# A change to a kernel

A Trainium2 kernel in raw Bass. Each change is traced through the code before it is run; then its result is given, and at the end why.

## The inputs

From the reference program:

~~~python
D_MODEL = 1024
BATCH = 1
SEQ = 512
DEPTH = 2
CHUNK = 64
N_MIXERS = 2
EPS = 1e-6
SSD_EXPAND = 2
SSD_D_INNER = SSD_EXPAND * D_MODEL
SSD_HEAD_DIM = 64
SSD_N_HEADS = SSD_D_INNER // SSD_HEAD_DIM
SSD_N_GROUPS = 8
SSD_HEADS_PER_GROUP = SSD_N_HEADS // SSD_N_GROUPS
SSD_D_STATE = 128
SSD_CONV_W = 4
SSD_BC_DIM = SSD_N_GROUPS * SSD_D_STATE
SSD_CONV_DIM = SSD_D_INNER + 2 * SSD_BC_DIM
SSD_IN_DIM = SSD_D_INNER + SSD_CONV_DIM + SSD_N_HEADS
SC_WIDTH = D_MODEL
SC_CONV_W = 3
FFN_HIDDEN = 2816
FFN_CONV_W = 3
N_SSD_LAYERS = (DEPTH + 1) // 2
N_SC_LAYERS = DEPTH // 2
kernel_name = "hybrid_ssd_shortconv_convffn_sandwich"
_drawn_inputs = setup_inputs
def setup_inputs(seed: int = 0) -> dict:
    key = jax.random.key(seed)
    ks = jax.random.split(key, 20)
    f32 = jnp.float32
    nrm = lambda k, shape, s: jax.random.normal(k, shape, f32) * s
    x = jax.random.normal(ks[0], (BATCH, SEQ, D_MODEL), f32)
    gains = lambda k: 1.0 + nrm(k, (DEPTH, D_MODEL), 0.02)
    dt0 = jnp.exp(jax.random.uniform(ks[8], (N_SSD_LAYERS, SSD_N_HEADS), f32,
                                     np.float32(np.log(1e-3)), np.float32(np.log(1e-1))))
    return {
        "x": x,
        "mix_pre_g": gains(ks[1]),
        "mix_post_g": gains(ks[2]),
        "ffn_pre_g": gains(ks[3]),
        "ffn_post_g": gains(ks[4]),
        "ssd_w_in": nrm(ks[5], (N_SSD_LAYERS, D_MODEL, SSD_IN_DIM), D_MODEL ** -0.5),
        "ssd_conv_w": nrm(ks[6], (N_SSD_LAYERS, SSD_CONV_W, SSD_CONV_DIM), SSD_CONV_W ** -0.5),
        "ssd_conv_b": nrm(ks[7], (N_SSD_LAYERS, SSD_CONV_DIM), 0.01),
        "ssd_dt_bias": dt0 + jnp.log(-jnp.expm1(-dt0)),
        "ssd_A_log": jnp.log(jax.random.uniform(ks[9], (N_SSD_LAYERS, SSD_N_HEADS), f32, 1.0, 16.0)),
        "ssd_D": 1.0 + nrm(ks[10], (N_SSD_LAYERS, SSD_N_HEADS), 0.1),
        "ssd_norm_w": 1.0 + nrm(ks[11], (N_SSD_LAYERS, SSD_D_INNER), 0.02),
        "ssd_w_out": nrm(ks[12], (N_SSD_LAYERS, SSD_D_INNER, D_MODEL), SSD_D_INNER ** -0.5),
        "sc_w_in": nrm(ks[13], (N_SC_LAYERS, D_MODEL, 3 * SC_WIDTH), D_MODEL ** -0.5),
        "sc_conv_w": nrm(ks[14], (N_SC_LAYERS, SC_CONV_W, SC_WIDTH), SC_CONV_W ** -0.5),
        "sc_w_out": nrm(ks[15], (N_SC_LAYERS, SC_WIDTH, D_MODEL), SC_WIDTH ** -0.5),
        "ffn_w_up": nrm(ks[16], (DEPTH, D_MODEL, 2 * FFN_HIDDEN), D_MODEL ** -0.5),
        "ffn_conv_w": nrm(ks[17], (DEPTH, FFN_CONV_W, FFN_HIDDEN), FFN_CONV_W ** -0.5),
        "ffn_conv_b": nrm(ks[18], (DEPTH, FFN_HIDDEN), 0.01),
        "ffn_w_down": nrm(ks[19], (DEPTH, FFN_HIDDEN, D_MODEL), FFN_HIDDEN ** -0.5),
    }
def setup_inputs(seed=0):
    import zlib
    import numpy as np
    out = dict(_drawn_inputs(seed))
    spreads = {}
    factors = {'ffn_post_g': 3.155, 'ssd_conv_b': 3.454, 'ffn_conv_b': 6.286}
    for name, (base, spread) in spreads.items():
        noise = np.random.default_rng([zlib.crc32(name.encode()), seed]).standard_normal(out[name].shape)
        drawn = base * np.exp(spread * noise) if base else spread * noise
        out[name] = __import__('jax').numpy.asarray(drawn.astype(out[name].dtype))
    for name, factor in factors.items():
        out[name] = (out[name] * factor).astype(out[name].dtype)
    return out
~~~

## The kernel

This version passes the check below. Parts that the changes do not touch are left out, as marked.

~~~python
from contextlib import ExitStack
import concourse.bass as bass
from concourse import mybir
F32 = mybir.dt.float32
F32R = mybir.dt.float32r
ALU = mybir.AluOpType
ACT = mybir.ActivationFunctionType
P = 128
EPS = 1e-6
KT = 8
def build(nc, x, mix_pre_g, mix_post_g, ffn_pre_g, ffn_post_g, ssd_w_in, ssd_conv_w, ssd_conv_b,
          ssd_dt_bias, ssd_A_log, ssd_D, ssd_norm_w, ssd_w_out, sc_w_in, sc_conv_w, sc_w_out,
          ffn_w_up, ffn_conv_w, ffn_conv_b, ffn_w_down, out):
    _, T, D = x.shape
    C = T // P
    DT = D // P
    DEPTH = mix_pre_g.shape[0]
    INNER = ssd_norm_w.shape[1]
    IT = INNER // P
    HEADS = ssd_D.shape[1]
    GROUPS = 8
    HG = HEADS // GROUPS
    XG = IT // GROUPS
    HX = HG // XG
    HD = P // HX
    STATE = P
    SSD_CW = ssd_conv_w.shape[1]
    CONV_T = ssd_conv_w.shape[2] // P
    W = sc_conv_w.shape[2]
    WT = W // P
    HIDDEN = ffn_conv_b.shape[1]
    FT = HIDDEN // P
    CW = ffn_conv_w.shape[1]
    LATER = T - P
    EXPS = 3 + XG * HX
    HALF_D = D // 2
    assert (T, D, C, DT, DEPTH, IT, FT, HD, CW, SSD_CW) == (512, 1024, 4, 8, 2, 16, 22, 64, 3, 4)
    def col_ssd_w(tap, t):
        return 0, tap * CONV_T + t
    def col_ssd_b(t):
        return 1, t
    GAINS = CONV_T
    def col_gain(which, layer, k):
        return 1, GAINS + which * DEPTH * DT + layer * DT + k
    NORM_W = GAINS + 2 * DEPTH * DT
    MIX_PRE, FFN_PRE = range(2)
    def col_norm_w(t):
        return 1, NORM_W + t
    def col_ffn_w(layer, tap, t):
        return 2 + layer, tap * FT + t
    def col_ffn_b(layer, t):
        return 2, CW * FT + layer * FT + t
    def col_sc_w(tap, t):
        return 3, CW * FT + tap * WT + t
    PAGES = {
# ... lines 56 to 63 left out
    ROWS = {n: max(at + s.shape[0] for at, s in page) for n, page in PAGES.items()}
    N_PAGE1 = len(PAGES[1])
    N_PARAM = sum(len(page) for page in PAGES.values())
# ... lines 67 to 69 left out
    AT_X, AT_B = INNER, 2 * INNER
    AT_C = AT_B + GROUPS * STATE
    AT_DT = AT_C + GROUPS * STATE
    def tall(src, at):
        return src[:, :, at:at + P], "p (k n) -> p k n"
    def flat(src, k):
        return src[k * P:(k + 1) * P, :], None
    SOURCES = []
# ... lines 78 to 81 left out
    U_OUT = len(SOURCES)
    SOURCES += [flat(ssd_w_out[0], k) for k in range(IT)]
    U_UP, U_DOWN = [0, 0], [0, 0]
    for layer in range(DEPTH):
        if layer == 1:
            U_SC = len(SOURCES)
            SOURCES += [tall(w_sc, part * W + i * P) for i in range(WT) for part in (1, 2, 0)]
            U_SCO = len(SOURCES)
# ... lines 90 to 94 left out
    U_END = len(SOURCES)
    GU = 6
    SLOTS = 5
    def slot(u):
        return u % 3 if u < U_OUT else (u - U_OUT) % SLOTS
    def before(u):
        if u < U_OUT + 3:
            return u - 3 if u >= 3 else None
        return u - SLOTS if u >= U_OUT + SLOTS else None
    class Back:
        def __init__(self, nth, unit, groups, banks, tiles, gain, pre):
            self.nth, self.unit, self.groups, self.banks, self.tiles = nth, unit, groups, banks, tiles
            self.gain, self.pre = gain, pre
            self.end = unit + tiles
    LAST = 4
# ... lines 110 to 115 left out
    UP_BANKS = [(6, 7, 0, 1), (0, 1, 2, 3)]
    SC_BANKS = (2, 3, 4, 5, 6, 7)
    AHEAD = 3
    LAG = 2
    acs_dram = nc.dram_tensor("acs_dram", [HEADS, T], F32, kind="Internal").ap()
    ctx = ExitStack()
    with ctx:
        def sb(name, shape, dt=F32, stack=ctx):
            return stack.enter_context(nc.sbuf_tensor(name, shape, dt))
        def sem(name):
            return ctx.enter_context(nc.semaphore(name))
        bank = [ctx.enter_context(nc.psum_tensor(f"bank{n}", [P, 512], F32)) for n in range(8)]
        x_tok = sb("x_tok", [P, C, D])
# ... lines 129 to 136 left out
        def col(n, per=1):
            at = small_at[0]
            small_at[0] = at + n * per
            assert small_at[0] <= P
            return small[:, at:at + n * per].rearrange("p (n c) -> p n c", n=n) if per > 1 else small[:, at:at + n]
        ones, eps, unread, q_tok = col(1), col(1), col(1 + DEPTH), col(C)
        sums, rest_sum, root, r_post = col(4, 2 * C), col(4, C), col(4, C), col(4, C)
# ... lines 144 to 156 left out
            square, total = sb("square", [P, 2, T], stack=ssd), sb("total", [P, T], stack=ssd)
# ... lines 158 to 181 left out
                scaled = sb("scaled", [P, 2, D], stack=at_boundary)
# ... lines 183 to 189 left out
        acs_stored, acs_landed, g_landed, out_stored = (sem(n) for n in ("acs_stored", "acs_landed", "g_landed", "out_stored"))
        w_hi_done, w_lo_done, unit_done = sem("w_hi_done"), sem("w_lo_done"), sem("unit_done")
        consts_done, x_squared, r_tok_root, r_tok_done = (sem(n) for n in ("consts_done", "x_squared", "r_tok_root", "r_tok_done"))
        xn_ready, xn_turned, page1_turned, pages_turned, par1_done, par_done = (
            sem(n) for n in ("xn_ready", "xn_turned", "page1_turned", "pages_turned", "par1_done", "par_done"))
        pair_done, wdt_split, dt_row_mm, dt_row_done = (sem(n) for n in ("pair_done", "wdt_split", "dt_row_mm", "dt_row_done"))
        dt_mm, dt_act, dt_vec, acs_mm, acs_row_done, acs_tok_done, pads_done = (
            sem(n) for n in ("dt_mm", "dt_act", "dt_vec", "acs_mm", "acs_row_done", "acs_tok_done", "pads_done"))
        h0_hi_done, h0_lo_done = sem("h0_hi_done"), sem("h0_lo_done")
        evicted, seg_done, exps_done, conv_step, silu_done = (
            sem(n) for n in ("evicted", "seg_done", "exps_done", "conv_step", "silu_done"))
        cb_turned, b_tok_done, mask_step, scan_done = (sem(n) for n in ("cb_turned", "b_tok_done", "mask_step", "scan_done"))
        x_tok_turned, xdt_done, states_mm, prev0_done, state_step = (
            sem(n) for n in ("x_tok_turned", "xdt_done", "states_mm", "prev0_done", "state_step"))
        y_mm, y_step, y_hi_done, y_lo_done = (sem(n) for n in ("y_mm", "y_step", "y_hi_done", "y_lo_done"))
        squared, summed, y_sum_mm, q_done = (sem(n) for n in ("squared", "summed", "y_sum_mm", "q_done"))
        proj_done, sq_done, rest_done, root_done, scaled_done, r_post_done, x_done = (
            sem(n) for n in ("proj_done", "sq_done", "rest_done", "root_done", "scaled_done", "r_post_done", "x_done"))
        x_sq_done, x_turned, hi_done, lo_done = (sem(n) for n in ("x_sq_done", "x_turned", "hi_done", "lo_done"))
        pre_root, pre_done, row_mm, row_done, row2_done = (sem(n) for n in ("pre_root", "pre_done", "row_mm", "row_done", "row2_done"))
        gate_in, side_in, acc_done, tap_done, act_done, gated_done, hid_hi_done, hid_lo_done = (
            sem(n) for n in ("gate_in", "side_in", "acc_done", "tap_done", "act_done", "gated_done", "hid_hi_done", "hid_lo_done"))
        def one(page_col):
            return par[:, page_col[0], page_col[1]:page_col[1] + 1]
        HID0 = [0, FT, FT + WT]
        GROUP_BANKS = (6, 7, 0, 1, 0, 1)
        block = ctx.enter_context(nc.Block())
        @block.sync
        def _(sp):
            def load(u):
                src, view = SOURCES[u]
                if u >= 2:
                    sp.wait_ge(w_lo_done, u - 1)
                dst = w_raw[:, u % 2, :]
                sp.dma_start(dst.rearrange(view, n=P) if view else dst, src).then_inc(raw_landed[u % 2], 16)
            def load_gain(b):
                if b.nth == 0:
                    sp.wait_ge(y_lo_done, IT)
                else:
                    sp.wait_ge(scaled_done, 8 * b.nth)
                sp.dma_start(g_row[:], b.gain.partition_broadcast(P)).then_inc(g_landed, 16)
            for c in range(C):
                sp.dma_start(x_tok[:, c, :], x[0, c * P:(c + 1) * P, :]).then_inc(x_landed[c], 16)
            for at, src in PAGES[1]:
                sp.dma_start(pages[at:at + src.shape[0], 1, :], src).then_inc(page1_landed, 16)
            sp.dma_start(wdt_raw[:], w_in[:, :, AT_DT:AT_DT + HEADS]).then_inc(wdt_landed, 16)
            load(0)
            sp.dma_start(a_log_b[:], ssd_A_log[0].partition_broadcast(P)).then_inc(small_landed, 16)
            sp.dma_start(dt_bias_b[:], ssd_dt_bias[0].partition_broadcast(P)).then_inc(small_landed, 16)
            load(1)
            for n in (0, 2, 3):
                for at, src in PAGES[n]:
                    sp.dma_start(pages[at:at + src.shape[0], n, :], src).then_inc(params_landed, 16)
            sp.dma_start(d_b[:], ssd_D[0].partition_broadcast(P)).then_inc(small_landed, 16)
            for g in range(GROUPS):
                for u in range(GU * g, GU * g + GU):
                    if u >= 2:
                        load(u)
                    if u == GU * g + (2 if g else 4):
                        if g == 0:
                            sp.wait_ge(acs_stored, 16)
                        else:
                            sp.wait_ge(exps_done, EXPS * g)
                        sp.dma_start(acs_b[:], acs_dram[g * HG:(g + 1) * HG, :].partition_broadcast(P)).then_inc(acs_landed, 16)
            for b in back:
                first = {0: U_OUT, 1: U_UP[0], 2: U_SC, 3: U_UP[1]}[b.nth]
                for u in range(first, b.end):
                    load(u)
                    if u == b.end - LAST - 2:
                        load_gain(b)
            for c in range(C):
                for half in range(2):
                    sp.wait_ge(x_done, 8 * 3 + 2 * c + half + 1)
                    cols = slice(half * HALF_D, (half + 1) * HALF_D)
                    sp.dma_start(out[0, c * P:(c + 1) * P, cols], x_tok[:, c, cols]).then_inc(out_stored, 16)
            sp.wait_ge(out_stored, 16 * 2 * C)
        @block.gpsimd
        def _(pool):
            pool.memset(eps[:], EPS).then_inc(consts_done, 1)
            pool.memset(ident[:], 1.0).then_inc(consts_done, 1)
            pool.memset(tri[:], 1.0).then_inc(consts_done, 1)
            pool.wait_ge(consts_done, 3)
            pool.affine_select(out=ident[:], in_=ident[:], compare_op=ALU.is_equal, fill=0.0, base=0,
                               pattern=[[-1, P]], channel_multiplier=1).then_inc(consts_done, 1)
            pool.affine_select(out=tri[:], in_=tri[:], compare_op=ALU.is_ge, fill=0.0, base=0,
                               pattern=[[1, P]], channel_multiplier=-1).then_inc(consts_done, 1)
            pool.memset(ones[:], 1.0).then_inc(consts_done, 1)
            pool.wait_ge(consts_done, 5)
            pool.tensor_tensor(pair[:], ident[:, 0:HEADS], ident[:, HEADS:2 * HEADS], ALU.add).then_inc(pair_done, 1)
            pool.memset(total[:], 0.0).then_inc(summed, 1)
            for n in range(IT - 1):
                pool.wait_ge(squared, n + 1)
                pool.wait_ge(summed, n + 1)
                pool.tensor_tensor(total[:], total[:], square[:, n % 2, :], ALU.add).then_inc(summed, 1)
        @block.scalar
        def _(act):
            split_at = [0]
            def splits_to(end):
                for u in range(split_at[0], min(end, U_END)):
                    act.wait_ge(raw_landed[u % 2], 16 * (u // 2 + 1))
                    if before(u) is not None:
                        act.wait_ge(unit_done, before(u) + 1)
                    elif u == U_OUT + 3:
                        act.wait_ge(seg_done, GROUPS)
                    elif u == U_OUT + 4:
                        act.wait_ge(scan_done, GROUPS)
                    nc.scalar.activation(w_hi[slot(u)][:], w_raw[:, u % 2, :], ACT.Copy).then_inc(w_hi_done, 1)
                    split_at[0] = u + 1
            act.wait_ge(consts_done, 1)
            nc.scalar.activation(unread[:, 0:1], eps[:], ACT.Sqrt)
            for c in range(C):
                act.wait_ge(x_landed[c], 16)
                nc.scalar.activation(xn_tok[:, c, :], x_tok[:, c, :], ACT.Square, accum_out=sum_sq[:, c:c + 1]).then_inc(x_squared, 1)
                act.wait_ge(x_squared, c + 1)
                nc.scalar.activation(r_tok[:, c:c + 1], sum_sq[:, c:c + 1], ACT.Sqrt, bias=eps[:], scale=1.0 / D).then_inc(r_tok_root, 1)
# ... lines 305 to 324 left out
            act.wait_ge(par_done, 1)
            def conv_in(g, f, page_tile, split=True):
                act.wait_ge(unit_done, GU * g + f + 1)
                if f >= 2:
                    act.wait_ge(conv_step, 12 * g + (f - 1) * (SSD_CW - 1))
                u = bank[GROUP_BANKS[f]][:]
                nc.scalar.copy(pad[:, f % 2, SSD_CW - 1:SSD_CW - 1 + T], u)
                nc.scalar.activation(feat[:, f, :], u, ACT.Identity, bias=one(col_ssd_b(page_tile)),
                                     scale=one(col_ssd_w(SSD_CW - 1, page_tile))).then_inc(evicted, 1)
                if split:
                    splits_to(GU * g + f + 4)
            def conv_out(g, f):
                act.wait_ge(conv_step, 12 * g + (f + 1) * (SSD_CW - 1))
                nc.scalar.activation(feat[:, f, :], feat[:, f, :], ACT.Silu).then_inc(silu_done, 1)
# ... lines 339 to 351 left out
            def exps(g):
                act.wait_ge(seg_done, g + 1)
                nc.scalar.activation(mask[:], mask[:], ACT.Exp).then_inc(exps_done, 1)
                nc.scalar.activation(decay[:], decay[:], ACT.Exp).then_inc(exps_done, 1)
                nc.scalar.activation(c_decay[:], acs_b[:].rearrange("p h (c l) -> p h c l", l=P)[:, :, 0:C - 1, P - 1],
                                     ACT.Exp).then_inc(exps_done, 1)
            def exps_row(g):
                if g:
                    act.wait_ge(y_step, 8 * (g - 1) + 7)
                for j in range(XG):
                    for h in range(HX):
                        rows = slice(h * HD, (h + 1) * HD)
                        nc.scalar.activation(e_row[rows, j, :], acs_b[rows, j * HX + h, P:], ACT.Exp).then_inc(exps_done, 1)
            for g in range(GROUPS):
# ... lines 366 to 379 left out
                act.wait_ge(cb_turned, 2 * g + 2)
                nc.scalar.copy(b_tok[:], bank[3][:, 0:LATER]).then_inc(b_tok_done, 1)
                if g == 0:
                    exps_row(g)
# ... lines 384 to 391 left out
                for j in range(XG):
# ... lines 393 to 395 left out
                    if n >= 2:
                        act.wait_ge(summed, n)
                    nc.scalar.activation(square[:, n % 2, :], feat[:, 2 + j, :], ACT.Square).then_inc(squared, 1)
                if g < GROUPS - 1:
                    conv_in(g + 1, 1, CONV_T - GROUPS + g + 1)
                    exps_row(g + 1)
            x_sums_so_far = [0]
            def post_sum(b, c, half):
                if 2 * c + half < 7:
                    act.wait_ge(proj_done, 7 * b.nth + 2 * c + half + 1)
                else:
                    act.wait_ge(unit_done, b.end)
                at = 2 * c + half
                if x_sums_so_far[0]:
# ... lines 410 to 422 left out
            def pre_sum(b, c):
                act.wait_ge(x_done, 8 * b.nth + 2 * c + 2)
                if x_sums_so_far[0]:
                    act.wait_ge(x_sq_done, x_sums_so_far[0])
                x_sums_so_far[0] += 1
                nc.scalar.activation(r_row[:].rearrange("p a t -> p (a t)"), x_tok[:, c, :], ACT.Square,
                                     accum_out=x_sums[:, b.nth, c:c + 1]).then_inc(x_sq_done, 1)
            def high(b, c):
                for q in range(2):
                    act.wait_ge(x_turned, 8 * b.nth + 2 * c + q + 1)
                    for i in range(4):
                        k = 4 * q + i
                        last = nc.scalar.activation(h_hi[:, k, c * P:(c + 1) * P], bank[b.banks[c][q]][:, i * P:(i + 1) * P],
                                                    ACT.Copy, scale=one(col_gain(*b.pre, k)))
                    last.then_inc(hi_done, 1)
# ... lines 438 to 466 left out
            def ffn_up(layer, t):
                u, n = U_UP[layer] + 2 * t, HID0[2 * layer] + t
                act.wait_ge(gate_in, n + 1)
                nc.scalar.activation(acc[:], cpad[:, CW - 1:CW - 1 + T], ACT.Identity, bias=one(col_ffn_b(layer, t)),
                                     scale=one(col_ffn_w(layer, CW - 1, t))).then_inc(acc_done, 1)
                splits_to(u + 4)
                act.wait_ge(tap_done, 2 * n + 2)
                nc.scalar.activation(acc[:], acc[:], ACT.Silu).then_inc(act_done, 1)
                splits_to(u + 5)
                act.wait_ge(gated_done, n + 1)
                nc.scalar.activation(hid_hi[:, t, :], gated[:], ACT.Copy).then_inc(hid_hi_done, 1)
            def sc_in(i):
                u, n = U_SC + 3 * i, HID0[1] + i
                splits_to(u + 4)
                act.wait_ge(gate_in, n + 1)
                nc.scalar.activation(acc[:], cpad[:, CW - 1:CW - 1 + T], ACT.Copy, scale=one(col_sc_w(CW - 1, i))).then_inc(acc_done, 1)
                splits_to(u + 6)
                act.wait_ge(gated_done, n + 1)
                nc.scalar.activation(hid_hi[:, i, :], gated[:], ACT.Copy).then_inc(hid_hi_done, 1)
# ... lines 486 to 502 left out
        def _(dve):
            split_at = [0]
            def splits_to(end):
                for u in range(split_at[0], min(end, U_END)):
                    dve.wait_ge(w_hi_done, u + 1)
                    nc.vector.tensor_tensor(w_lo[slot(u)][:], w_raw[:, u % 2, :], w_hi[slot(u)][:].bitcast(F32),
                                            ALU.subtract).then_inc(w_lo_done, 1)
                    split_at[0] = u + 1
# ... lines 511 to 520 left out
            for k in range(DT):
                dve.wait_ge(h0_hi_done, k + 1)
                nc.vector.scalar_tensor_tensor(out=h_lo[:, k, :], in0=bank[k % 6][:], scalar=one(col_gain(MIX_PRE, 0, k)),
                                               in1=h_hi[:, k, :].bitcast(F32), op0=ALU.mult, op1=ALU.subtract).then_inc(h0_lo_done, 1)
                if k == 1:
                    splits_to(1)
            splits_to(3)
            def conv(g, f, page_tile, split=True):
                dve.wait_ge(evicted, GU * g + f + 1)
                for tap in range(SSD_CW - 1):
                    if tap:
                        dve.wait_ge(conv_step, 12 * g + 3 * f + tap)
                    nc.vector.scalar_tensor_tensor(out=feat[:, f, :], in0=pad[:, f % 2, tap:tap + T],
                                                   scalar=one(col_ssd_w(tap, page_tile)), in1=feat[:, f, :],
                                                   op0=ALU.mult, op1=ALU.add).then_inc(conv_step, 1)
                if split:
                    splits_to(GU * g + f + 4)
# ... lines 538 to 540 left out
            nc.vector.tensor_tensor(dt_u[:].rearrange(per_c, c=C), bank[4][:, 0:C * HEADS].rearrange(per_c, c=C),
                                    dt_bias_b[:].unsqueeze(1).to_broadcast([P, C, HEADS]), ALU.add).then_inc(dt_vec, 1)
            for h in range(HX):
                nc.vector.tensor_copy(d_col[h * HD:(h + 1) * HD, :], d_b[h * HD:(h + 1) * HD, :].rearrange("p (t h) -> p h t", h=HX)[:, h, :])
            conv(0, 0, CONV_T - 2 * GROUPS, split=False)
            dve.wait_ge(dt_act, 4)
            nc.vector.scalar_tensor_tensor(out=dt_tok[:].rearrange("p c h -> p (c h)"), in0=dt_u[:], scalar=0.0, in1=dt_e[:],
                                           op0=ALU.max, op1=ALU.add).then_inc(dt_vec, 1)
            dve.wait_ge(dt_vec, 2)
            nc.vector.scalar_tensor_tensor(out=a_tok[:].rearrange(per_c, c=C), in0=dt_tok[:], scalar=-1.0,
                                           in1=a_log_b[:].unsqueeze(1).to_broadcast([P, C, HEADS]),
                                           op0=ALU.mult, op1=ALU.mult).then_inc(dt_vec, 1)
            splits_to(4)
            dve.wait_ge(acs_mm, 2)
# ... lines 555 to 557 left out
            def segments(g):
                dve.wait_ge(acs_landed, 16 * (g + 1))
                if g:
                    dve.wait_ge(scan_done, g)
                nc.vector.tensor_tensor(decay[:], acs_b[:].rearrange("p h (c l) -> p h c l", l=P)[:, :, 0:C - 1, P - 1],
                                        acs_tok[:, 0:C - 1, g * HG:(g + 1) * HG].rearrange("p c h -> p h c"), ALU.subtract)
                for h in range(HG):
                    for c in range(C):
                        span = slice(c * P, (c + 1) * P)
                        last = nc.vector.tensor_scalar(mask[:, h, span], acs_b[:, h, span], acs_tok[:, c, g * HG + h:g * HG + h + 1],
                                                       0.0, ALU.subtract, ALU.min)
                last.then_inc(seg_done, 1)
            def by_head(ap):
                return ap.rearrange("p (h e) -> p h e", e=HD)
            for g in range(GROUPS):
# ... lines 573 to 580 left out
                nc.vector.tensor_tensor(cbm[:].rearrange("p (c l) -> p c l", l=P), bank[2][:].rearrange("p (c l) -> p c l", l=P),
                                        tri[:].unsqueeze(1).to_broadcast([P, C, P]), ALU.mult).then_inc(mask_step, 1)
                for j in range(XG):
                    dve.wait_ge(x_tok_turned, XG * g + j + 1)
                    nc.vector.tensor_tensor(
                        xdt[:, :, j * P:(j + 1) * P].rearrange("p c (h e) -> p c h e", e=HD),
                        bank[4 + j][:].rearrange("p (c h e) -> p c h e", c=C, e=HD),
                        dt_tok[:, :, g * HG + j * HX:g * HG + (j + 1) * HX].unsqueeze(3).to_broadcast([P, C, HX, HD]),
                        ALU.mult).then_inc(xdt_done, 1)
                dve.wait_ge(xdt_done, 3 * g + 2)
                dve.wait_ge(exps_done, EXPS * g + 3)
                nc.vector.tensor_tensor(
                    xdd[:].rearrange("p c (h e) -> p c h e", e=HD),
                    xdt[:, 0:C - 1, :].rearrange("p c (h e) -> p c h e", e=HD),
                    decay[:].rearrange("p h c -> p c h").unsqueeze(3).to_broadcast([P, C - 1, HG, HD]),
                    ALU.mult).then_inc(xdt_done, 1)
                dve.wait_ge(mask_step, 2 * g + 1)
                dve.wait_ge(exps_done, EXPS * g + 3)
                nc.vector.tensor_tensor(mask[:], mask[:], cbm[:].unsqueeze(1).to_broadcast([P, HG, T]), ALU.mult).then_inc(mask_step, 1)
                splits_to(GU * g + 4 + 4)
                dve.wait_ge(states_mm, 2 * g + 2)
                dve.wait_ge(prev0_done, g + 1)
                for c in range(1, C - 1):
                    if c > 1:
                        dve.wait_ge(state_step, 4 * g + 2 * (c - 1))
                    nc.vector.tensor_tensor(by_head(prev[:, c, :]), by_head(prev[:, c - 1, :]),
                                            c_decay[:, :, c:c + 1].to_broadcast([P, HG, HD]), ALU.mult).then_inc(state_step, 1)
                    dve.wait_ge(state_step, 4 * g + 2 * (c - 1) + 1)
                    nc.vector.tensor_tensor(prev[:, c, :], prev[:, c, :],
                                            bank[6 + c // 2][:, c % 2 * HG * HD:(c % 2 + 1) * HG * HD], ALU.add).then_inc(state_step, 1)
                splits_to(GU * g + 5 + 4)
                if g < GROUPS - 1:
# ... lines 613 to 615 left out
                for j in range(XG):
                    at = 8 * g + 4 * j
                    dve.wait_ge(y_mm, XG * g + j + 1)
                    nc.vector.tensor_tensor(e_row[:, j, :], e_row[:, j, :], bank[2 + j][:, P:], ALU.mult).then_inc(y_step, 1)
                    nc.vector.scalar_tensor_tensor(out=feat[:, 2 + j, :], in0=feat[:, 2 + j, :],
                                                   scalar=d_col[:, g * XG + j:g * XG + j + 1], in1=bank[4 + j][:],
                                                   op0=ALU.mult, op1=ALU.add).then_inc(y_step, 1)
                    dve.wait_ge(y_step, at + 2)
                    nc.vector.tensor_tensor(feat[:, 2 + j, P:], feat[:, 2 + j, P:], e_row[:, j, :], ALU.add).then_inc(y_step, 1)
                    dve.wait_ge(y_step, at + 3)
                    nc.vector.tensor_tensor(feat[:, 2 + j, :], feat[:, 2 + j, :], z_act[:, j, :], ALU.mult).then_inc(y_step, 1)
                for j in range(XG):
                    n = XG * g + j
                    dve.wait_ge(y_hi_done, n + 1)
                    nc.vector.scalar_tensor_tensor(out=y_lo[:, n, :], in0=feat[:, 2 + j, :],
                                                   scalar=one(col_norm_w(n)), in1=y_hi[:, n, :].bitcast(F32),
                                                   op0=ALU.mult, op1=ALU.subtract).then_inc(y_lo_done, 1)
                if g < GROUPS - 1:
                    splits_to(GU * (g + 1) + 4)
            def scale(b, c, half):
                at = 8 * b.nth + 2 * c + half
                cols = slice(half * HALF_D, (half + 1) * HALF_D)
                if c == 0 and half == 0:
                    dve.wait_ge(g_landed, 16 * (b.nth + 1))
                dve.wait_ge(sq_done, at + 1)
                nc.vector.tensor_tensor(scaled[:, c % 2, cols], bank[b.banks[c][half]][:], g_row[:, cols], ALU.mult).then_inc(scaled_done, 1)
            def residual(b, c):
                dve.wait_ge(root_done, C * b.nth + c + 1)
                nc.vector.reciprocal(r_post[:, b.nth, c:c + 1], root[:, b.nth, c:c + 1]).then_inc(r_post_done, 1)
                dve.wait_ge(scaled_done, 8 * b.nth + 2 * c + 2)
                dve.wait_ge(r_post_done, C * b.nth + c + 1)
                for half in range(2):
                    cols = slice(half * HALF_D, (half + 1) * HALF_D)
                    nc.vector.scalar_tensor_tensor(out=x_tok[:, c, cols], in0=scaled[:, c % 2, cols], scalar=r_post[:, b.nth, c:c + 1],
                                                   in1=x_tok[:, c, cols], op0=ALU.mult, op1=ALU.add).then_inc(x_done, 1)
            def low(b, c):
                for q in range(2):
                    dve.wait_ge(hi_done, 8 * b.nth + 2 * c + q + 1)
                    for i in range(4):
                        k, cols = 4 * q + i, slice(c * P, (c + 1) * P)
                        last = nc.vector.scalar_tensor_tensor(out=h_lo[:, k, cols], in0=bank[b.banks[c][q]][:, i * P:(i + 1) * P],
                                                              scalar=one(col_gain(*b.pre, k)), in1=h_hi[:, k, cols].bitcast(F32),
                                                              op0=ALU.mult, op1=ALU.subtract)
                    last.then_inc(lo_done, 1)
            def boundary(b):
                splits_to(b.end + 1)
                scale(b, 0, 0)
                scale(b, 0, 1)
                residual(b, 0)
                scale(b, 1, 0)
                scale(b, 1, 1)
                residual(b, 1)
                if b.pre:
# ... lines 669 to 686 left out
                dve.wait_ge(row_done, b.nth + 1)
            def taps(n, cols):
                dve.wait_ge(acc_done, n + 1)
                for tap in range(CW - 1):
                    if tap:
                        dve.wait_ge(tap_done, 2 * n + tap)
                    nc.vector.scalar_tensor_tensor(out=acc[:], in0=cpad[:, tap:tap + T], scalar=one(cols(tap)), in1=acc[:],
                                                   op0=ALU.mult, op1=ALU.add).then_inc(tap_done, 1)
            def low_hidden(n, t):
                dve.wait_ge(hid_hi_done, n + 1)
                nc.vector.tensor_tensor(hid_lo[:, t, :], gated[:], hid_hi[:, t, :].bitcast(F32), ALU.subtract).then_inc(hid_lo_done, 1)
            sides = [0]
            def ffn_up(layer, t):
                u, n = U_UP[layer] + 2 * t, HID0[2 * layer] + t
                banks = [UP_BANKS[layer][2 * (t % 2) + half] for half in range(2)]
                dve.wait_ge(unit_done, u + 1)
                nc.vector.tensor_tensor(cpad[:, CW - 1:CW - 1 + T], bank[banks[0]][:], r_row[:, 0, :], ALU.mult).then_inc(gate_in, 1)
                splits_to(u + 4)
                taps(n, lambda tap: col_ffn_w(layer, tap, t))
                dve.wait_ge(unit_done, u + 2)
                nc.vector.tensor_tensor(side[:], bank[banks[1]][:], r_row[:, 0, :], ALU.mult).then_inc(side_in, 1)
                sides[0] += 1
                splits_to(u + 5)
                dve.wait_ge(side_in, sides[0])
                dve.wait_ge(act_done, HID0[layer] + t + 1 if layer == 0 else FT + t + 1)
                nc.vector.tensor_tensor(gated[:], side[:], acc[:], ALU.mult).then_inc(gated_done, 1)
                low_hidden(n, t)
            def sc_in(i):
                u, n = U_SC + 3 * i, HID0[1] + i
                banks = [SC_BANKS[3 * (i % 2) + part] for part in range(3)]
                dve.wait_ge(unit_done, u + 1)
                nc.vector.tensor_tensor(side[:], bank[banks[0]][:], r_row[:, 1, :], ALU.mult).then_inc(side_in, 1)
                sides[0] += 1
                splits_to(u + 4)
                dve.wait_ge(side_in, sides[0])
                dve.wait_ge(unit_done, u + 2)
                nc.vector.tensor_tensor(cpad[:, CW - 1:CW - 1 + T], side[:], bank[banks[1]][:], ALU.mult).then_inc(gate_in, 1)
                splits_to(u + 5)
                taps(n, lambda tap: col_sc_w(tap, i))
                dve.wait_ge(unit_done, u + 3)
                nc.vector.tensor_tensor(side[:], bank[banks[2]][:], r_row[:, 0, :], ALU.mult).then_inc(side_in, 1)
                sides[0] += 1
                splits_to(u + 6)
                dve.wait_ge(side_in, sides[0])
                dve.wait_ge(tap_done, 2 * n + 2)
                nc.vector.tensor_tensor(gated[:], side[:], acc[:], ALU.mult).then_inc(gated_done, 1)
                low_hidden(n, i)
            def clear_pad(n):
                nc.vector.memset(cpad[:, 0:CW - 1], 0.0).then_inc(pads_done, 1)
                dve.wait_ge(pads_done, n)
# ... lines 737 to 741 left out
            clear_pad(3)
            nc.vector.tensor_tensor(r_row[:, 1, :], r_row[:, 0, :], r_row[:, 0, :], ALU.mult).then_inc(row2_done, 1)
            dve.wait_ge(row2_done, 1)
            for i in range(WT):
# ... lines 746 to 752 left out
        def _(pe):
            def three(dst, wh, wl, xh, xl, start, stop):
                nc.tensor.matmul(dst, wh, xh, start=start, stop=False)
                nc.tensor.matmul(dst, wl, xh, start=False, stop=False)
                return nc.tensor.matmul(dst, wh, xl, start=False, stop=stop)
            def keep_warm(n, spare):
                for _ in range(n):
                    nc.tensor.matmul(bank[spare][:, 0:P], tri[:], ident[:], start=True, stop=True)
            def unit(u, dst, behind={}):
                pe.wait_ge(w_lo_done, u + 1)
                hi, lo = w_hi[slot(u)], w_lo[slot(u)]
                for k in range(KT):
                    cols = slice(k * P, (k + 1) * P)
                    last = three(dst, hi[:, cols], lo[:, cols], h_hi[:, k, :], h_lo[:, k, :], k == 0, k == KT - 1)
                    if k in behind:
                        behind[k]()
                last.then_inc(unit_done, 1)
            def half_unit(u, b, dst, part):
                if part == 0:
                    pe.wait_ge(w_lo_done, u + 1)
                hi, lo = w_hi[slot(u)], w_lo[slot(u)]
                span = slice(2 * part * P, 2 * (part + 1) * P)
                for k in range(KT):
                    if u == b.end and k % 4 == 0:
                        pe.wait_ge(lo_done, 8 * b.nth + 4 * part + 2 + k // 4 + 1)
                    cols = slice(k * P, (k + 1) * P)
                    last = three(dst[:, span], hi[:, cols], lo[:, cols], h_hi[:, k, span], h_lo[:, k, span], k == 0, k == KT - 1)
                if part:
                    last.then_inc(unit_done, 1)
            def turn(b, c):
                for q in range(2):
                    pe.wait_ge(x_done, 8 * b.nth + 2 * c + q + 1)
                    for i in range(4):
                        k = 4 * q + i
                        last = nc.tensor.transpose(bank[b.banks[c][q]][:, i * P:(i + 1) * P], x_tok[:, c, k * P:(k + 1) * P], ident[:])
                    last.then_inc(x_turned, 1)
# ... lines 789 to 819 left out
            def enter(b, banks):
                for n in range(AHEAD):
                    if n == AHEAD - 1:
                        turn(b, 3)
                    half_unit(b.end + n, b, bank[banks[n]], 0)
                for n in range(AHEAD):
                    half_unit(b.end + n, b, bank[banks[n]], 1)
                pe.wait_ge(pre_done, b.nth + 1)
                for c in range(C):
                    last = nc.tensor.transpose(bank[b.banks[3][0]][:, c * P:(c + 1) * P],
                                               r_pre_tok[:, b.nth, c:c + 1].to_broadcast([P, P]), ident[:])
                last.then_inc(row_mm, 1)
            def turn_xn(k, c):
                return nc.tensor.transpose(bank[k % 6][:, c * P:(c + 1) * P], xn_tok[:, c, k * P:(k + 1) * P], ident[:])
            pe.wait_ge(consts_done, 5)
            keep_warm(10, 7)
            for c in range(C):
# ... lines 837 to 841 left out
                if c == 1:
                    pe.wait_ge(page1_landed, 16 * N_PAGE1)
                    nc.tensor.transpose(bank[6][:, 0:ROWS[1]], pages[0:ROWS[1], 1, :], ident[0:ROWS[1], 0:ROWS[1]]).then_inc(page1_turned, 1)
                if c == 0:
                    keep_warm(4, 7)
            def turn_dt():
                pe.wait_ge(pair_done, 1)
                for c in range(C):
                    last = nc.tensor.matmul(bank[4][:, c * HEADS:(c + 1) * HEADS], dt_row[:, c * P:(c + 1) * P], pair[0:2 * HEADS, :],
                                            start=True, stop=True)
                last.then_inc(dt_mm, 1)
            def turn_pages():
                pe.wait_ge(params_landed, 16 * (N_PARAM - N_PAGE1))
                for n in (0, 2, 3):
                    last = nc.tensor.transpose(bank[5][:, n * P:n * P + ROWS[n]], pages[0:ROWS[n], n, :], ident[0:ROWS[n], 0:ROWS[n]])
                last.then_inc(pages_turned, 1)
            def turn_acs():
                pe.wait_ge(dt_vec, 3)
                for c in range(C):
                    last = nc.tensor.matmul(bank[2][0:HEADS, c * P:(c + 1) * P], a_tok[:, c * HEADS:(c + 1) * HEADS], tri[:],
                                            start=True, stop=True)
                last.then_inc(acs_mm, 1)
                nc.tensor.matmul(bank[3][:, 0:C * HEADS], tri[:], a_tok[:], start=True, stop=True).then_inc(acs_mm, 1)
            pe.wait_ge(wdt_split, 2)
            hi, lo = w_hi[slot(0)], w_lo[slot(0)]
# ... lines 867 to 931 left out
                last.then_inc(scan_done, 1)
                pe.wait_ge(prev0_done, g + 1)
                pe.wait_ge(state_step, 4 * (g + 1))
                for j in range(XG):
                    for c in range(1, C):
                        last = nc.tensor.matmul(bank[2 + j][:, c * P:(c + 1) * P], prev[:, c - 1, j * P:(j + 1) * P],
                                                feat[:, 1, c * P:(c + 1) * P], start=True, stop=True)
                    last.then_inc(y_mm, 1)
                if g < GROUPS - 1:
                    unit(u + GU, bank[GROUP_BANKS[0]][:])
                    unit(u + GU + 1, bank[GROUP_BANKS[1]][:])
            def y_landed(k):
                pe.wait_ge(y_lo_done, k + 1)
            def z_taken():
                pe.wait_ge(evicted, GU * GROUPS)
            def y_taken():
                pe.wait_ge(y_step, 8 * (GROUPS - 1) + 6)
            def sum_y():
                pe.wait_ge(summed, IT)
                for c in range(C):
                    nc.tensor.matmul(bank[5][:, c:c + 1], total[:, c * P:(c + 1) * P], ones[:], start=c == 0, stop=False)
                pe.wait_ge(squared, IT)
                for c in range(C):
                    last = nc.tensor.matmul(bank[5][:, c:c + 1], square[:, (IT - 1) % 2, c * P:(c + 1) * P], ones[:],
                                            start=False, stop=c == C - 1)
                last.then_inc(y_sum_mm, 1)
            def q_taken():
                pe.wait_ge(q_done, 1)
            def y_out():
                y_taken()
                sum_y()
            project(back[0], y_hi, y_lo, y_landed, {1: z_taken, 2: y_taken}, {(3, 0): y_out, (3, 1): q_taken})
            def up(layer):
                b = back[2 * layer]
                banks = UP_BANKS[layer]
                enter(b, banks)
                for n in range(AHEAD, 2 * FT):
                    t = n // 2
                    if t >= 2:
                        if n % 2 == 0:
                            pe.wait_ge(gate_in, HID0[2 * layer] + t - 1)
                        else:
                            pe.wait_ge(side_in, (0, FT + 2 * WT)[layer] + t - 1)
                    unit(U_UP[layer] + n, bank[banks[n % 4]][:])
            def hid_landed(first):
                def wait(k):
                    pe.wait_ge(hid_lo_done, first + k + 1)
                return wait
            def taken(gates, sides):
                def wait():
                    pe.wait_ge(gate_in, gates)
                    pe.wait_ge(side_in, sides)
                return wait
# ... lines 985 to 987 left out
            for n in range(AHEAD, 3 * WT):
                i, part = n // 3, n % 3
                if i >= 2:
                    if part == 1:
                        pe.wait_ge(gate_in, HID0[1] + i - 1)
                    else:
                        pe.wait_ge(side_in, FT + 2 * (i - 2) + (1 if part == 0 else 2))
                unit(U_SC + n, bank[SC_BANKS[n % 6]][:])
            g1, s1 = HID0[1], FT
# ... lines 997 to 1002 left out
_INS = ["x", "mix_pre_g", "mix_post_g", "ffn_pre_g", "ffn_post_g", "ssd_w_in", "ssd_conv_w", "ssd_conv_b", "ssd_dt_bias",
        "ssd_A_log", "ssd_D", "ssd_norm_w", "ssd_w_out", "sc_w_in", "sc_conv_w", "sc_w_out", "ffn_w_up", "ffn_conv_w",
        "ffn_conv_b", "ffn_w_down"]
def kernel(**inputs):
# ... lines 1007 to 1011 left out
    for name in _INS:
        a = np.ascontiguousarray(inputs[name])
        arrays[f"in_{name}"] = a
        args.append(nc.dram_tensor(f"in_{name}", a.shape, mybir.dt.from_np(a.dtype), kind="ExternalInput").ap())
    args.append(nc.dram_tensor("out_0", inputs["x"].shape, F32, kind="ExternalOutput").ap())
# ... lines 1017 to 1020 left out
~~~

## The check

Each version is built for the chip and then run in the instruction-level simulator with its race detector on. The run must end, and the outputs must be finite and agree with the reference within bounds. A version can fail by a data race, a semaphore race, a deadlock, NaN or inf, wrong values, a read of memory that it has not written, or a refusal by the build. The simulator fills memory that was never written with NaN and refuses most reads of bytes that still belong to an earlier tile.

## Change 1, to the kernel above

~~~diff
--- before.py
+++ after.py
@@ -205,6 +205,7 @@
         squared, summed, y_sum_mm, q_done = (sem(n) for n in ("squared", "summed", "y_sum_mm", "q_done"))
         proj_done, sq_done, rest_done, root_done, scaled_done, r_post_done, x_done = (
             sem(n) for n in ("proj_done", "sq_done", "rest_done", "root_done", "scaled_done", "r_post_done", "x_done"))
+        quarter_scaled, x_quarter_done = sem("quarter_scaled"), sem("x_quarter_done")
         x_sq_done, x_turned, hi_done, lo_done = (sem(n) for n in ("x_sq_done", "x_turned", "hi_done", "lo_done"))
         pre_root, pre_done, row_mm, row_done, row2_done = (sem(n) for n in ("pre_root", "pre_done", "row_mm", "row_done", "row2_done"))
         gate_in, side_in, acc_done, tap_done, act_done, gated_done, hid_hi_done, hid_lo_done = (
@@ -257,12 +258,18 @@
                     load(u)
                     if u == b.end - LAST - 2:
                         load_gain(b)
-            for c in range(C):
+            for c in range(C - 1):
                 for half in range(2):
                     sp.wait_ge(x_done, 8 * 3 + 2 * c + half + 1)
                     cols = slice(half * HALF_D, (half + 1) * HALF_D)
                     sp.dma_start(out[0, c * P:(c + 1) * P, cols], x_tok[:, c, cols]).then_inc(out_stored, 16)
-            sp.wait_ge(out_stored, 16 * 2 * C)
+            sp.wait_ge(x_done, 8 * 3 + 2 * C - 1)
+            sp.dma_start(out[0, LATER:T, HALF_D:D], x_tok[:, C - 1, HALF_D:D]).then_inc(out_stored, 16)
+            sp.wait_ge(x_quarter_done, 1)
+            sp.dma_start(out[0, LATER:T, 0:D // 4], x_tok[:, C - 1, 0:D // 4]).then_inc(out_stored, 16)
+            sp.wait_ge(x_done, 8 * 3 + 2 * C)
+            sp.dma_start(out[0, LATER:T, D // 4:HALF_D], x_tok[:, C - 1, D // 4:HALF_D]).then_inc(out_stored, 16)
+            sp.wait_ge(out_stored, 16 * (2 * C + 1))
         @block.gpsimd
         def _(pool):
             pool.memset(eps[:], EPS).then_inc(consts_done, 1)
@@ -277,10 +284,16 @@
             pool.wait_ge(consts_done, 5)
             pool.tensor_tensor(pair[:], ident[:, 0:HEADS], ident[:, HEADS:2 * HEADS], ALU.add).then_inc(pair_done, 1)
             pool.memset(total[:], 0.0).then_inc(summed, 1)
-            for n in range(IT - 1):
+            for n in range(IT):
                 pool.wait_ge(squared, n + 1)
                 pool.wait_ge(summed, n + 1)
                 pool.tensor_tensor(total[:], total[:], square[:, n % 2, :], ALU.add).then_inc(summed, 1)
+            pool.wait_ge(scaled_done, 8 * 3 + 2 * C - 1)
+            pool.wait_ge(r_post_done, C * 3 + C)
+            quarter = scaled[:, (C - 1) % 2, 0:D // 4]
+            pool.tensor_scalar(quarter, quarter, r_post[:, 3, C - 1:C], None, ALU.mult).then_inc(quarter_scaled, 1)
+            pool.wait_ge(quarter_scaled, 1)
+            pool.tensor_tensor(x_tok[:, C - 1, 0:D // 4], x_tok[:, C - 1, 0:D // 4], quarter, ALU.add).then_inc(x_quarter_done, 1)
         @block.scalar
         def _(act):
             split_at = [0]
@@ -644,10 +657,10 @@
                 nc.vector.reciprocal(r_post[:, b.nth, c:c + 1], root[:, b.nth, c:c + 1]).then_inc(r_post_done, 1)
                 dve.wait_ge(scaled_done, 8 * b.nth + 2 * c + 2)
                 dve.wait_ge(r_post_done, C * b.nth + c + 1)
-                for half in range(2):
-                    cols = slice(half * HALF_D, (half + 1) * HALF_D)
-                    nc.vector.scalar_tensor_tensor(out=x_tok[:, c, cols], in0=scaled[:, c % 2, cols], scalar=r_post[:, b.nth, c:c + 1],
-                                                   in1=x_tok[:, c, cols], op0=ALU.mult, op1=ALU.add).then_inc(x_done, 1)
+                parts = [(HALF_D, D), (D // 4, HALF_D)] if b.pre is None and c == C - 1 else [(0, HALF_D), (HALF_D, D)]
+                for at, end in parts:
+                    nc.vector.scalar_tensor_tensor(out=x_tok[:, c, at:end], in0=scaled[:, c % 2, at:end], scalar=r_post[:, b.nth, c:c + 1],
+                                                   in1=x_tok[:, c, at:end], op0=ALU.mult, op1=ALU.add).then_inc(x_done, 1)
             def low(b, c):
                 for q in range(2):
                     dve.wait_ge(hi_done, 8 * b.nth + 2 * c + q + 1)
@@ -947,13 +960,9 @@
             def y_taken():
                 pe.wait_ge(y_step, 8 * (GROUPS - 1) + 6)
             def sum_y():
-                pe.wait_ge(summed, IT)
+                pe.wait_ge(summed, IT + 1)
                 for c in range(C):
-                    nc.tensor.matmul(bank[5][:, c:c + 1], total[:, c * P:(c + 1) * P], ones[:], start=c == 0, stop=False)
-                pe.wait_ge(squared, IT)
-                for c in range(C):
-                    last = nc.tensor.matmul(bank[5][:, c:c + 1], square[:, (IT - 1) % 2, c * P:(c + 1) * P], ones[:],
-                                            start=False, stop=c == C - 1)
+                    last = nc.tensor.matmul(bank[5][:, c:c + 1], total[:, c * P:(c + 1) * P], ones[:], start=True, stop=True)
                 last.then_inc(y_sum_mm, 1)
             def q_taken():
                 pe.wait_ge(q_done, 1)
~~~

### Trace

1. Hunks in order.
 - Names: two new semaphores, `quarter_scaled` and `x_quarter_done`.
 - Sync: stores for chunks 0 to 2 stay in the loop. Chunk 3 becomes three stores (columns 512:1024, 0:256, 256:512). The final wait becomes `16 * (2 * C + 1)`.
 - GpSimd sum: the `total` loop grows from 15 to 16 trips, over `square`, `total`, `squared` and `summed`.
 - GpSimd tail: waits on `scaled_done` and `r_post_done`, an in-place multiply on `scaled[:, 1, 0:256]`, then an add into `x_tok[:, 3, 0:256]`.
 - Vector `residual`: for `b.pre is None and c == C - 1` the two parts are 512:1024 and 256:512.
 - Tensor `sum_y`: waits `summed` at 17, drops the `squared` wait and the four matmuls on `square`, and the remaining four into `bank[5]` become start and stop each.

2. Does the `total` loop count correctly? `memset(total)` takes `summed` to 1. Trip n=0 waits `squared` 1 and `summed` 1, adds slot 0, and gives 2. Trip n=7 waits 8 and 8, adds slot 1, and gives 9. Trip n=15 waits 16 and 16, adds slot 1, and gives 17. `sum_y` waits `IT + 1` = 17, so all sixteen squares are in `total`. No wait exceeds what is produced.

3. Can ScalarE overwrite a `square` slot before it is added? It waits `act.wait_ge(summed, n)` for n >= 2. Tile n reuses the slot of n-2, whose add raises `summed` to exactly n. For n=15, value 15 comes from add 13. Slot 1 of tile 15 has no later writer in the printed loop, so the sixteenth add reads a stable slot.

4. The removed `pe.wait_ge(squared, IT)` guarded only the removed reads of `square`. Could later tenants of those bytes have relied on TensorE as the last reader? `square` and `total` sit on the `ssd` stack, so their bytes can be reused, and the allocations are partly left out. The new read by GpSimd completes before `summed` reaches 17, which TensorE awaits before `y_sum_mm`. Anything formerly ordered after the TensorE read of `square` through `y_sum_mm` is therefore also after the GpSimd read. A tenant not so ordered would already have collided with the old TensorE reads of `total` and `square`. The chain `summed` to `sum_y` carries the ordering.

5. What do four starts in one bank do to `bank[5]`? The Trainium skill's PSUM page says that a first matmul clears the written bits of the whole bank in its quadrants, but not the data, and overwrites its own columns. Column c=0 is complete before c=1 clears bits, and no matmul returns to column 0. The values remain. An open group in bank 5 would have been hurt already by the old `start=c == 0`; the four are contiguous on TensorE, so nothing can open between them. `turn_dt` builds `bank[4]` the same way, with disjoint columns each started. The operands are still `total` as 128 stationary columns and `ones` as one moving column. `y_taken` in `y_out` still precedes, waiting `y_step` 62, which covers the vector read of bank 5 in group 7 (j=1, sixth step).

6. Values: the sum over partitions of the total over sixteen tiles equals the former fifteen plus the last. Only fp32 rounding order changes.

7. GpSimd tail, `scaled_done`. Boundary 3 counts from 24. `scale(b, c, half)` uses `at` = 24 + 2c + half, and `sq_done` waits follow that order. Chunk 3 half 0 is the 31st increment. The wait is 8*3 + 2*4 - 1 = 31, so columns 0:512 of slot 1 are written. Part of `boundary` is left out; the later calls are taken in the order that the `scaled_done` and `sq_done` numbers imply. All printed increments come from VectorE, so no other increment can satisfy it.

8. `r_post_done`: `residual` increments once per chunk, so chunk 3 of boundary 3 is number 16. The GpSimd wait is `C * 3 + C` = 16. The pointer scalar `r_post[:, 3, 3:4]` is [P, 1] fp32 in SBUF and already written.

9. Does the in-place write to `scaled[:, 1, 0:256]` collide with VectorE? `scale(3, 1)` writes 512:1024, and the two residual parts read 512:1024 and 256:512. All are disjoint from 0:256. The older read by chunk 1's residual stands before the 31st `scaled_done` on the strict FIFO vector queue, and the scale itself overwrote those bytes. This rests on `b.pre` being None for the last boundary; the construction of `back` is left out, but `if b.pre:` and `col_gain(*b.pre, k)` fit that. Had it been another empty value, VectorE would still take 0:512 and clash.

10. `x_tok[:, 3, 0:256]`: its previous writer is boundary 2's residual, earlier on VectorE. Its readers at boundary 2 are the ScalarE `pre_sum` and the TensorE `turn`. The last TensorE row transpose waits `pre_done`, and VectorE waits `row_done` before going on. The `scaled_done` wait passes that history to GpSimd. VectorE touched the same bytes under this history before the change.

11. GpSimd legality: `tensor_scalar` and `tensor_tensor` have SBUF operands only, so the no-PSUM rule is kept. The argument order matches the vector call `tensor_scalar(mask..., acs_tok..., 0.0, ALU.subtract, ALU.min)`, with None as second scalar. The add reads what the multiply wrote, and `pool.wait_ge(quarter_scaled, 1)` lies between. The skill's GPSIMD page asks for such a wait when cores read each other's partitions; here each core reads its own, and the wait is present anyway.

12. Sync stores. Chunk 2 ends at `x_done` 30. Wait 31 is the first residual part of chunk 3, 512:1024, and the store takes those columns. `x_quarter_done` 1 follows the GpSimd add, and the store takes 0:256. Wait 32 is the second part, 256:512, and the store matches. Columns 0:1024 are covered once. There are six plus three stores, so 9*16 = 144, equal to the final wait. Boundaries 0 to 2 keep their two parts and `x_done` numbering.

13. Deadlock: GpSimd has no later duty anyone needs besides `x_quarter_done`. VectorE waits for nothing from the tail. The sixteenth add needs ScalarE's last square, which depends only on earlier adds.

14. Weighing: no printed line yields a race, a miscount or a stale read. The riskiest access is the GpSimd update of `x_tok[:, 3, 0:256]` beside VectorE's residual; the `parts` line makes the ranges disjoint, and the waits at 31 and 16 close its inputs. The residual doubts are the unseen `b.pre` value and the builder's acceptance of `tensor_scalar` with a None second scalar on GpSimd. A pass is forecast.

Verdict before the run: it passes the check (chance of passing: 87 in 100).

### Result

The version passed the check. It also gave the right result on a Trainium2 chip.

## Why change 1 passed

A near version was refused by the build:

~~~text
ValueError: I-628: Engine Pool is invalid for TensorScalarPtr instruction. Must be DVE. A scalar_tensor_tensor runs only on the Vector engine (DVE), and the compiler refuses the program. Use nc.vector.scalar_tensor_tensor
  line 1024, in kernel: build(nc, *args)
  line 273, in build: @block.gpsimd
  line 293, in _: pool.scalar_tensor_tensor(out=x_tok[:, C - 1, 0:D // 4], in0=scaled[:, (C - 1) % 2, 0:D // 4], scalar=r_post[:, 3, C - 1:C],
~~~

From that version to this one:

~~~diff
--- before.py
+++ after.py
@@ -206,5 +206,5 @@
         proj_done, sq_done, rest_done, root_done, scaled_done, r_post_done, x_done = (
             sem(n) for n in ("proj_done", "sq_done", "rest_done", "root_done", "scaled_done", "r_post_done", "x_done"))
-        x_quarter_done = sem("x_quarter_done")
+        quarter_scaled, x_quarter_done = sem("quarter_scaled"), sem("x_quarter_done")
         x_sq_done, x_turned, hi_done, lo_done = (sem(n) for n in ("x_sq_done", "x_turned", "hi_done", "lo_done"))
         pre_root, pre_done, row_mm, row_done, row2_done = (sem(n) for n in ("pre_root", "pre_done", "row_mm", "row_done", "row2_done"))
@@ -291,6 +291,8 @@
             pool.wait_ge(scaled_done, 8 * 3 + 2 * C - 1)
             pool.wait_ge(r_post_done, C * 3 + C)
-            pool.scalar_tensor_tensor(out=x_tok[:, C - 1, 0:D // 4], in0=scaled[:, (C - 1) % 2, 0:D // 4], scalar=r_post[:, 3, C - 1:C],
-                                      in1=x_tok[:, C - 1, 0:D // 4], op0=ALU.mult, op1=ALU.add).then_inc(x_quarter_done, 1)
+            quarter = scaled[:, (C - 1) % 2, 0:D // 4]
+            pool.tensor_scalar(quarter, quarter, r_post[:, 3, C - 1:C], None, ALU.mult).then_inc(quarter_scaled, 1)
+            pool.wait_ge(quarter_scaled, 1)
+            pool.tensor_tensor(x_tok[:, C - 1, 0:D // 4], x_tok[:, C - 1, 0:D // 4], quarter, ALU.add).then_inc(x_quarter_done, 1)
         @block.scalar
         def _(act):
~~~

The change could most easily have broken at the residual it moves to GpSimd. The near version issued it there as one `pool.scalar_tensor_tensor(... op0=ALU.mult, op1=ALU.add)`, and the build refused it: "A scalar_tensor_tensor runs only on the Vector engine (DVE)". That rule comes from the message.

This version issues `pool.tensor_scalar(quarter, quarter, r_post[:, 3, C - 1:C], None, ALU.mult)` and then `pool.tensor_tensor(..., quarter, ALU.add)`, which the build accepts.

The split makes a new dependency: the add reads what the multiply wrote. `pool.wait_ge(quarter_scaled, 1)` orders it. What happens without that wait is not run.

The inputs are ordered by `scaled_done` at 31, after `scale` has written columns 0:512 of slot 1, and by `r_post_done` at 16. VectorE keeps out of 0:256 because `parts` gives it only 512:1024 and 256:512, and each store waits for its own part.

The sum change also holds: `summed` starts at 1 and gains sixteen adds, so `pe.wait_ge(summed, IT + 1)` at 17 covers every square, and the removed `squared` wait guarded only removed reads.

The trace in hindsight. The forecast was right. Step 11 decided it: it treats the multiply and the add as separate legal GpSimd instructions with a wait between; its argument from operand memory and vector syntax alone did not prove the opcode legal, and the accepted build does. Recounts agree: 17 for `summed`, 31 and 16 for the tail's waits, 62 for `y_step`, nine stores for 144. Step 13 says too much: the last square does not depend only on earlier adds, since it also reads `feat[:, 2 + j, :]`, which VectorE writes; of GpSimd's work it needs only what stands earlier in GpSimd's queue, so the finding of no deadlock stands. Steps 4, 7, 9 and 10 rest partly on left-out lines: the other allocations around those of `square` and `total`, the rest of `boundary`, and the construction of `back`. The result settles both doubts of step 14: `b.pre` is None at the last boundary, or VectorE would have updated columns 0:512 of the last chunk beside GpSimd's update of 0:256, and `tensor_scalar` with a None second scalar builds on GpSimd.

To carry over. When a fused multiply-add is moved from VectorE to GpSimd, check that the instruction itself is allowed there: `scalar_tensor_tensor` is not. When it is split in two, check for a semaphore wait between the multiply and the add that reads it.
